# A change to a kernel

A Trainium2 kernel in raw Bass. Each change is traced through the code before it is run; then its result is given, and at the end why.

## The inputs

From the reference program:

~~~python
D_MODEL = 1024
BATCH = 1
SEQ = 512
DEPTH = 1
D_MIX = D_MODEL
ATTN_HEAD_DIM = 64
ATTN_HEADS = (D_MIX // 2) // ATTN_HEAD_DIM
ATTN_KV_HEADS = 2
ATTN_WIDTH = ATTN_HEADS * ATTN_HEAD_DIM
ATTN_KV_WIDTH = ATTN_KV_HEADS * ATTN_HEAD_DIM
WINDOW = 128
BLOCK = 128
ROPE_THETA = 10000.0
GLA_HEADS = 4
GLA_WIDTH = D_MIX - ATTN_WIDTH
GLA_DV = GLA_WIDTH // GLA_HEADS
GLA_DK = GLA_DV // 2
GLA_QK_WIDTH = GLA_HEADS * GLA_DK
GLA_GATE_RANK = 16
GLA_GATE_TAU = 16.0
GLA_CHUNK = 64
D_FF = 2816
PLE_DIM = 256
EPS = 1e-6
IN_SIZES = (ATTN_WIDTH, ATTN_KV_WIDTH, ATTN_KV_WIDTH,
            GLA_QK_WIDTH, GLA_QK_WIDTH, GLA_WIDTH, GLA_GATE_RANK, GLA_WIDTH)
D_IN = sum(IN_SIZES)
DEPTH_2 = 2
MEM_LEN = 256
BLOCK_Q = 128
CONV_W = 3
CONV_CH = D_MODEL // 2
DIFF_HEADS = 4
DIFF_HEAD_DIM = 64
DIFF_V_DIM = 2 * DIFF_HEAD_DIM
DIFF_QK = DIFF_HEADS * 2 * DIFF_HEAD_DIM
DIFF_WIDTH = DIFF_HEADS * DIFF_V_DIM
EVEN_IN = 3 * CONV_CH + 2 * DIFF_QK + DIFF_WIDTH
SB_HEADS = 16
def setup_inputs(seed=0):
    out = dict(first_inputs(seed))
    for name, value in second_inputs(seed + 1).items():
        if name != "x":
            out[name + "_2"] = value
    return out
def setup_inputs(seed=0):
    import zlib
    import numpy as np
    out = dict(_drawn_inputs(seed))
    spreads = {}
    factors = {'q_norm': 8.0,
     'k_norm': 7.386,
     'attn_sinks': 8.0,
     'ple_gate_norm': 4.704,
     'norm_xattn_2': 8.0,
     'norm_mem_2': 8.0,
     'norm_ffn_2': 3.997,
     'even_q_gain_2': 7.149,
     'even_k_gain_2': 7.4,
     'even_subln_2': 6.174,
     'x_q_gain_2': 8.0,
     'x_k_gain_2': 8.0}
    for name, (base, spread) in spreads.items():
        noise = np.random.default_rng([zlib.crc32(name.encode()), seed]).standard_normal(out[name].shape)
        drawn = base * np.exp(spread * noise) if base else spread * noise
        out[name] = __import__('jax').numpy.asarray(drawn.astype(out[name].dtype))
    for name, factor in factors.items():
        out[name] = (out[name] * factor).astype(out[name].dtype)
    return out
~~~

## The kernel

This version passes the check below. Parts that the changes do not touch are left out, as marked.

~~~python
from contextlib import ExitStack
import concourse.bass as bass
import numpy as np
from concourse import mybir
P = 128
SEQ = 512
D = 1024
KT = D // P
DFF = 2816
FT = DFF // P
EPS = 1e-6
NEG = -1e30
TILES = 16
SLAB = TILES * P
# ... lines 15 to 21 left out
GROUPS = [8, 8, 6]
DOWN = KT // 2
MLP_SLABS = sum(GROUPS) + DOWN * len(GROUPS)
# ... lines 25 to 42 left out
PIECES = 4
# ... lines 44 to 67 left out
def spread_quarters(steps):
    at, ends, i = {}, {}, 0
    for c, n in enumerate(steps):
# ... lines 71 to 83 left out
    at, out = 0, {}
# ... lines 85 to 88 left out
GAIN_SIZES = [("ffn1", KT), ("mix", KT), ("ffn2", KT), ("ple_gate", KT), ("ple", KT),
# ... lines 90 to 93 left out
GAIN, GAINS = column_map(GAIN_SIZES)
# ... lines 95 to 109 left out
def build(nc, wstream, gains, conv_w, lam_in, base, rope, later, gla_masks, alibi, gate_up,
          x_in, p_in, mem_in, out):
    ctx = ExitStack()
    with ctx:
        def sb(name, shape, dt=FP32, scope=ctx):
            return scope.enter_context(nc.sbuf_tensor(name, shape, dt))
        def sem(name):
            return ctx.enter_context(nc.semaphore(name))
# ... lines 118 to 124 left out
        w_hi = sb("w_hi", [P, 4, SLAB], FP32R)
# ... lines 126 to 165 left out
        w_raw = sb("w_raw", [P, 2, SLAB])
        ident = sb("ident", [P, P])[:]
        g_sb = sb("g_sb", [P, GAINS])
# ... lines 169 to 192 left out
        def gcol(name, k=0, n=1):
            return g_sb[:, GAIN[name] + k:GAIN[name] + k + n]
# ... lines 195 to 237 left out
            od_v = sb("od_v", [P, NB, D], FP32, s)
            od_mask = sb("od_mask", [P, 3, P], FP32, s)
            od_later = sb("od_later", [P, 3, P], FP32R, s)
            od_a = sb("od_a", [P, 2, TRI], FP32, s)
        ps = ctx.enter_context(nc.psum_tensor("ps", [P, 8, SEQ], FP32))
        w_landed = [sem(f"w_landed{i}") for i in range(2)]
        piece_landed = [[sem(f"piece_landed{c}{q}") for q in range(PIECES)] for c in range(2)]
        piece_hi_ready = sem("piece_hi_ready")
        piece_ready = sem("piece_ready")
        half_done = sem("half_done")
        half_kept = sem("half_kept")
        w_hi_ready = sem("w_hi_ready")
        w_ready = sem("w_ready")
        slab_done = sem("slab_done")
        acc_free = sem("acc_free")
        x_landed = [sem(f"x_landed{q}") for q in range(4)]
        base_landed = sem("base_landed")
        gains_landed = sem("gains_landed")
        op_used = sem("op_used")
        op_hi_ready = sem("op_hi_ready")
        op_ready = sem("op_ready")
        h_ready = sem("h_ready")
        scaled_ready = sem("scaled_ready")
        sil_ready = sem("sil_ready")
        tap_ready = sem("tap_ready")
        conv_ready = sem("conv_ready")
        xsq_ready = sem("xsq_ready")
        xsq_used = sem("xsq_used")
        sums_cut = sem("sums_cut")
        sums_summed = sem("sums_summed")
# ... lines 268 to 284 left out
        ident_ready = sem("ident_ready")
# ... lines 286 to 323 left out
        mem_ready = sem("mem_ready")
        head_half = sem("head_half")
        z_done = sem("z_done")
        sp_ready = sem("sp_ready")
        softplus_cut = sem("softplus_cut")
        later_ready = sem("later_ready")
        arg_ready = sem("arg_ready")
        a_made = sem("a_made")
        stick_ready = sem("stick_ready")
        o_read = sem("o_read")
        aux = {k: sem("landed_" + k) for k in
               ["m1_c", "gup", "gl_mask", "p", "bias", "lam", "mem0", "mem1", "taps0", "taps1", "od_mask"]}
# ... lines 336 to 341 stand in the diff
            if AT_MIX1 + MIX1_SLABS <= c < AT_MIX1 + MIX1_SLABS + DOWN:
                return [5, 0, 2, 5][c - AT_MIX1 - MIX1_SLABS]
            if AT_EVEN + EVEN_FIRST <= c < AT_EVEN + EVEN_SLABS:
                return 2
            if c == AT_EVEN + EVEN_SLABS:
                return 6
            return 2 * (c % 2)
        def acc(c, j):
            return ps[:, pair_of(c) + j, :]
        def acc_rows(c):
            b = pair_of(c)
            return ps[:, b:b + 2, :].rearrange("p b (r n) -> p (b r) n", r=2)
        def scores_of(it, j, w):
            return ps[:, 4 + 2 * (it % 2) + j, 0:w]
        def piece_of_slab(tile, q):
            n = KT // PIECES * P
            return tile.rearrange("p (j q n) -> p j q n", j=2, q=PIECES, n=n)[:, :, q, :]
# ... lines 359 to 396 left out
            return pair_of(AT_ODD + ODD_SLABS - 1) + t % 2
        def unit_parts(t, u):
            at, w = UNIT_AT[u], UNIT_COLUMNS[u]
            if u == 0 and t % 2 == 0:
                tiles = (od_s_even, od_hi_even, od_lo_even)
            else:
                tiles = (od_s, od_hi, od_lo)
            return [tile[:, :, at:at + w] for tile in tiles]
        def head_sums():
            return ps[:, 4:6, 256:512]
        def spread(ap, n):
            return ap.unsqueeze(1).to_broadcast([ap.shape[0], n, ap.shape[1]])
# ... lines 409 to 416 stand in the diff
                             x_in[:, 2 * q * SEQ:(2 * q + 2) * SEQ]).then_inc(x_landed[q], 16)
            for q in range(PIECES):
                sp.dma_start(piece_of_slab(w_raw[:, 1, :], q), piece_of_slab(wstream[1], q)
                             ).then_inc(piece_landed[1][q], 16)
            sp.dma_start(base_in[:, 0:3 * P], base).then_inc(base_landed, 16)
            pairs = (SLABS - 2) // 2
            with sp.Fori(0, pairs) as i:
                for c in range(2):
                    sp.wait_ge(w_ready, 2 * i + (c + 1))
                    sp.dma_start(w_raw[:, c, :],
                                 wstream[bass.ds(2 * i + (c + 2), 1)].rearrange("a p n -> (a p) n")
                                 ).then_inc(w_landed[c], 16)
            for s in range(2 + 2 * pairs, SLABS):
                sp.wait_ge(w_ready, s - 1)
                sp.dma_start(w_raw[:, s % 2, :], wstream[s]).then_inc(w_landed[s % 2], 16)
            for d in range(DOWN - 1):
                sp.wait_ge(acc_free, SLABS - DOWN + d + 3)
                sp.dma_start(out[:, 2 * d * SEQ:(2 * d + 2) * SEQ],
                             x[:, 2 * d:2 * d + 2, :].rearrange("p k n -> p (k n)")).then_inc(out_written, 16)
            for j in range(2):
                k = KT - 2 + j
                if j:
                    sp.wait_ge(acc_free, SLABS + 2)
                else:
                    sp.wait_ge(half_kept, 1)
                sp.dma_start(out[:, k * SEQ:(k + 1) * SEQ], x[:, k, :]).then_inc(out_written, 16)
            sp.wait_ge(out_written, 16 * (DOWN + 1))
        @block.gpsimd
        def _(pool):
            for t in range(5):
                pool.wait_ge(rs_used, t + 1)
                if t >= 3:
                    pool.wait_ge(rot_read, t - 2)
                for a in range(4):
                    to, of = slice(32 * a, 32 * a + 32), slice(32 * (a ^ 1), 32 * (a ^ 1) + 32)
                    pool.dma_start(swapped(t)[to, :], rotated_tile(t)[of, :]).then_inc(rot_ready[t], 16)
        @block.tensor
        def _(pe):
            n = {"cut": 0, "cuts": 0, "op": 0, "h": 0, "sq": 0, "job": 0, "it": 0, "xsq": 0, "norm": 0, "pair": 0}
            mm_ = nc.tensor.matmul
            def start_slab(c, off=0):
                pe.wait_ge(w_ready, off + (c + 1))
# ... lines 459 to 465 stand in the diff
                    if pieces and k % 2 == 0:
                        if k < KT - 2:
                            pe.wait_ge(piece_ready, (PIECES - 1) * c + k // 2 + 1)
                        else:
                            start_slab(c)
                    if wait is not None:
                        pe.wait_ge(wait[0], wait[1] + (k + 1))
                    for j in js:
                        o, w = acc(c, j)[:, 0:cols], slice((j * kt + k) * P, (j * kt + k + 1) * P)
                        mm_(o, w_hi[:, c % 4, w], hi[:, k, 0:cols], start=(k == 0), stop=False)
                        mm_(o, w_hi[:, c % 4, w], lo[:, k, 0:cols], start=False, stop=False)
# ... lines 477 to 483 stand in the diff
                start_slab(c)
                wh = w_hi[:, c % 4, :].rearrange("p (k n) -> p k n", k=KT)
                wl = w_lo[:, c % 4, :].rearrange("p (k n) -> p k n", k=KT)
                for r in range(NB):
                    o = acc_rows(c)[:, r, 0:cols]
                    for k in range(KT):
                        xh, xl = op_hi[:, k, r * P:(r + 1) * P], op_lo[:, k, r * P:(r + 1) * P]
                        mm_(o, xh, wh[:, k, 0:cols], start=(k == 0), stop=False)
                        mm_(o, xl, wh[:, k, 0:cols], start=False, stop=False)
                        mm = mm_(o, xh, wl[:, k, 0:cols], start=False, stop=(k == KT - 1))
                    if r == NB - 1:
# ... lines 495 to 497 left out
            def sum_squares(tiles, mat=ones, cols=SEQ, bank=None):
                if n["job"] >= 2:
                    pe.wait_ge(rs_ready, n["job"] - 1)
                bank = JOB_BANKS[n["job"] % 2] if bank is None else bank
# ... lines 502 to 507 left out
            def sum_cut(mat, parts, bank, count=1, cols=SEQ):
# ... lines 509 to 512 left out
                for i, part in enumerate(parts):
# ... lines 514 to 517 left out
            def sum_rows(cols=SEQ, in_parts=True):
                n["xsq"] += KT
                if n["norm"]:
                    pe.wait_ge(rs_x_ready, n["norm"])
                if n["job"]:
                    pe.wait_ge(rs_ready, n["job"])
                if in_parts:
                    n["cuts"] += 1
                    pe.wait_ge(sums_cut, n["cuts"])
                    for i, part in enumerate(sums_parts()):
                        mm = mm_(ps[:, SS, :], ones_r, part, start=(i == 0), stop=(i == 1))
                else:
                    pe.wait_ge(xsq_used, n["xsq"])
                    mm = mm_(ps[:, SS, 0:cols], ones, sums[:, 0:cols], start=True, stop=True)
                if cols < SEQ:
                    for b in range(cols // P):
                        mm = mm_(ps[:, 5, b:b + 1], sums[:, b * P:(b + 1) * P], ones[:, 0:1],
                                 start=True, stop=True)
                mm.then_inc(sums_summed, 1)
                n["norm"] += 1
# ... lines 538 to 545 left out
            def by_halves(c, kt, half, hi=h_hi, lo=h_lo, last=False):
                start_slab(c)
                for j in range(2):
                    for k in range(kt):
                        o, w = acc(c, j), slice((j * kt + k) * P, (j * kt + k + 1) * P)
                        mm_(o, w_hi[:, c % 4, w], hi[:, k, :], start=(k == 0), stop=False)
                        mm_(o, w_hi[:, c % 4, w], lo[:, k, :], start=False, stop=False)
                        mm = mm_(o, w_lo[:, c % 4, w], hi[:, k, :], start=False, stop=(k == kt - 1))
                        if last and j and k < kt - 1:
                            mm.then_inc(op_used, 1)
                    mm.then_inc(slab_done if j else half, 1)
            def embeddings(c):
                start_slab(c)
                pe.wait_ge(p_cut, 2)
                for o in range(KT):
                    if o >= 5:
                        pe.wait_ge(emb_kept, o - 4)
                    for k in range(2):
                        w = slice((o * 2 + k) * P, (o * 2 + k + 1) * P)
                        mm_(emb_bank(o), w_hi[:, c % 4, w], pl_hi[:, k, :], start=(k == 0), stop=False)
                        mm_(emb_bank(o), w_hi[:, c % 4, w], pl_lo[:, k, :], start=False, stop=False)
# ... lines 567 to 574 stand in the diff
                            by_halves(c + d, size, half_done)
                        else:
# ... lines 577 to 592 stand in the diff
                down(at + 24 + GROUPS[2] + emb, GROUPS[2], 0, n["h"] + 16, emb)
                n["op"] += KT
                n["h"] += FT
            def project(at, memory=False, first=0):
                for d in range(first, DOWN):
                    to_features(at + d, wait=(op_ready, n["op"]) if d == 0 else None, last=(d == DOWN - 1))
                    if memory and d == 1:
                        sum_rows(MEM, in_parts=False)
                n["op"] += KT
            def quarter_features(c, q, halves_first=False):
                if q == 0:
                    start_slab(c)
                j, upper = (q % 2, q // 2) if halves_first else (q // 2, q % 2)
                for k in range(KT // 2 * upper, KT // 2 * (upper + 1)):
                    w = slice((j * KT + k) * P, (j * KT + k + 1) * P)
                    mm_(acc(c, j), w_hi[:, c % 4, w], op_hi[:, k, :], start=(k == 0), stop=False)
                    mm_(acc(c, j), w_hi[:, c % 4, w], op_lo[:, k, :], start=False, stop=False)
# ... lines 610 to 614 left out
            def eighth_features(c, e):
# ... lines 616 to 618 left out
                for k in range(2 * (e % 4), 2 * (e % 4) + 2):
                    w = slice((j * KT + k) * P, (j * KT + k + 1) * P)
                    mm_(acc(c, j), w_hi[:, c % 4, w], op_hi[:, k, :], start=(k == 0), stop=False)
                    mm_(acc(c, j), w_hi[:, c % 4, w], op_lo[:, k, :], start=False, stop=False)
# ... lines 623 to 625 left out
            def eighth_positions(c, e):
# ... lines 627 to 629 left out
                wh = w_hi[:, c % 4, :].rearrange("p (k n) -> p k n", k=KT)
# ... lines 631 to 639 left out
            def attention(slabs, items, score_parts, p_blocks, outputs, turn_banks, between, scored=None, late=()):
                i0, N, T = n["it"], len(items), len(turn_banks)
                pe.wait_ge(rs_used, n["job"])
                for i in range(N + 3):
                    if i < N:
                        if i >= 2:
                            pe.wait_ge(e_ready, i0 + i - 1)
                        if scored is not None:
                            scored(i)
                        parts = score_parts(i, *items[i])
                        for o, l, r, _ in parts:
                            mm_(o, l, r, start=True, stop=False, skip_group_check=True)
                        for o, _, _, bias in parts:
                            mm = mm_(o, ident_r[:], bias, start=False, stop=True, skip_group_check=True)
                        mm.then_inc(s_ready, 1)
                    if i not in late:
                        between(i)
                    if 2 <= i <= N + 1:
                        pe.wait_ge(p_ready, i0 + i - 1)
                        if i == 2:
                            pe.wait_ge(acc_free, slabs + 2)
                        if i - 2 >= T:
                            pe.wait_ge(pt_copied, i0 + i - 1 - T)
                        for b, src in enumerate(p_blocks(i0 + i - 2, *items[i - 2])):
                            mm = nc.tensor.transpose(ps[:, turn_banks[(i - 2) % T], b * P:(b + 1) * P], src, ident)
                        mm.then_inc(pt_ready, 1)
                    if i >= 3:
                        pe.wait_ge(pt_copied, i0 + i - 2)
                        outputs(i0 + i - 3, *items[i - 3])
# ... lines 669 to 674 stand in the diff
            sum_rows()
            to_features(c + 1)
            for t in range(2):
                sum_cut(halves_r, mix_parts(t), JOB_BANKS[n["job"] % 2])
            to_features(c + 2, js=(0,))
            for t in range(2):
                sum_cut(halves_r, mix_parts(t), JOB_BANKS[n["job"] % 2])
            to_positions(c + 3, P + RANK)
            sum_cut(halves_r, mix_parts(0), JOB_BANKS[n["job"] % 2])
            def turn_ranks():
                pe.wait_ge(glr_ready, 1)
                for b in range(NB):
# ... lines 687 to 696 left out
            to_features(c + 5)
# ... lines 698 to 722 left out
            pe.wait_ge(ident_ready, 1)
# ... lines 724 to 789 left out
            def half_features(c, upper):
                for k in range(KT // 2 * upper, KT // 2 * (upper + 1)):
# ... lines 792 to 797 left out
                    for j in range(2):
                        o, w = acc(c, j), slice((j * KT + k) * P, (j * KT + k + 1) * P)
                        mm_(o, w_hi[:, c % 4, w], op_hi[:, k, :], start=(k == 0), stop=False)
                        mm_(o, w_hi[:, c % 4, w], op_lo[:, k, :], start=False, stop=False)
# ... lines 802 to 813 left out
            for d in range(2, DOWN):
                to_features(c + d, last=(d == DOWN - 1))
            n["op"] += KT
            mlp(AT_MLP2, True)
            to_features(AT_PLE, wait=(op_ready, n["op"]))
            sum_rows()
            for d in range(1, DOWN - 1):
                to_features(AT_PLE + d)
# ... lines 822 to 824 left out
            for d in range(4):
                to_features(c + d, wait=(op_ready, n["op"]) if d == 0 else None,
                            between=sum_rows if d == 1 else None)
# ... lines 828 to 852 left out
            def out_tile(c, k, first=False, last=False):
                pe.wait_ge(op_ready, n["op"] + DIFF_OPERANDS.index(k) + 1)
                for j in range(2):
                    o, w = acc(c, j), slice((j * KT + k) * P, (j * KT + k + 1) * P)
                    mm_(o, w_hi[:, c % 4, w], op_hi[:, k, :], start=first, stop=False)
                    mm_(o, w_hi[:, c % 4, w], op_lo[:, k, :], start=False, stop=False)
# ... lines 859 to 905 left out
            sum_rows(MEM, in_parts=False)
            project(out_slab, first=2)
            def cross(at, layer):
# ... lines 909 to 911 left out
                def project_keys(h):
# ... lines 913 to 918 left out
                    for k in range(KT):
                        if h == 0:
                            pe.wait_ge(mem_ready, KT * layer + k + 1)
                        for j in range(2):
                            o, w = ps[:, keys, j * MEM:(j + 1) * MEM], slice((j * KT + k) * P, (j * KT + k + 1) * P)
                            mm_(o, w_hi[:, c % 4, w], cr_mhi[:, k, :], start=(k == 0 and j == 0), stop=False,
                                skip_group_check=True)
                            mm_(o, w_hi[:, c % 4, w], cr_mlo[:, k, :], start=False, stop=False,
# ... lines 927 to 930 left out
                def project_values(h, rows=(0, 1)):
# ... lines 932 to 938 left out
                    wh = w_hi[:, c % 4, :].rearrange("p (k n) -> p k n", k=KT)
# ... lines 940 to 949 left out
                def out_part(j, tiles):
                    c = at + CROSS_SLABS
                    for k in tiles:
                        pe.wait_ge(op_ready, n["op"] + k + 1)
                        w = slice((j * KT + k) * P, (j * KT + k + 1) * P)
                        mm_(acc(c, j), w_hi[:, c % 4, w], op_hi[:, k, :], start=(k == 0), stop=False)
                        mm_(acc(c, j), w_hi[:, c % 4, w], op_lo[:, k, :], start=False, stop=False)
# ... lines 957 to 962 left out
                for h in range(4):
                    if h == 0:
                        to_features(at + QUERY_SLABS[h], wait=(op_ready, n["op"]), between=sum_rows)
                        sum_cut(ones_r, key_parts(), query_bank(n["job"]), 2, MEM)
                    else:
                        to_features(at + QUERY_SLABS[h])
# ... lines 969 to 1031 left out
                for d in range(1, DOWN):
                    to_features(at + CROSS_SLABS + d, last=(d == DOWN - 1))
# ... lines 1034 to 1036 left out
            for d in range(8):
                to_features(AT_ODD + d, wait=(op_ready, n["op"]) if d == 0 else None)
                if d == 0:
                    sum_rows()
# ... lines 1041 to 1056 left out
            def stick_exponent(t, u):
                pe.wait_ge(softplus_cut, 3 * t + u + 1)
                for j in range(2):
                    _, hi, lo = unit_parts(t, u)
# ... lines 1061 to 1063 left out
                    for kb in UNITS[u]:
                        z = block_at(kb)[1]
                        for b in range(kb + 1, NB):
                            (of, at), w = block_at(b), SEQ - b * P
                            a0 = z + (b - kb) * P
                            _, hi, lo = unit_parts(t, of)
# ... lines 1070 to 1109 left out
        def _(act):
# ... lines 1111 to 1114 left out
            def high(c, off=0, half=0):
                if c >= SLABS:
                    return
                act.wait_ge(w_landed[c % 2], 16 * half + 16 * (c // 2))
                if c >= 4:
                    act.wait_ge(slab_done, off + (c - 3))
                elif c == 3:
                    act.wait_ge(slab_done, off + 1)
                f_(w_hi[:, c % 4, :], w_raw[:, c % 2, :], ACT.Copy).then_inc(w_hi_ready, 1)
# ... lines 1124 to 1132 left out
            def square_made(src, slab=None):
                if slab is not None:
# ... lines 1135 to 1139 left out
            def inverse_rms(size, cols=SEQ, tiles=1, bank=None, src=None):
# ... lines 1141 to 1144 left out
                bank = JOB_BANKS[n["job"] % 2] if bank is None else bank
                o = rs[:, n["job"] % 2, 0:cols]
                if src is None:
# ... lines 1148 to 1159 left out
            def norm_x(name, at, early):
                def high_part(k):
                    f_(op_hi[:, k, :], x[:, k, :], ACT.Copy, scale=gcol(name, k)).then_inc(op_hi_ready, 1)
                def updated(k):
                    if at:
                        act.wait_ge(acc_free, at - DOWN + k // 2 + 3)
                    else:
                        act.wait_ge(x_landed[k // 2], 16)
# ... lines 1168 to 1172 left out
                if at:
                    high(at + 2)
# ... lines 1175 to 1191 left out
            def inverse_rms_x(row=rs_x, columns=None):
# ... lines 1193 to 1195 left out
                if columns is not None:
# ... lines 1197 to 1200 left out
                for dst, _ in pairs:
                    ins = f_(dst, dst, ACT.Exp, scale=-0.5)
                ins.then_inc(rs_x_ready, 1)
            def mlp(at, conv=False, emb=False):
                def up(c, f, i):
                    high(c + 3, 12 * i, 6 * i)
                    finish_up(c, f, i)
                def finish_up(c, f, i):
                    if conv:
                        act.wait_ge(scaled_ready, 8 * i + (n["h"] + f + 1))
                        act.wait_ge(h_ready, 8 * i + (n["h"] + f))
                        for j in range(2):
                            if j:
                                act.wait_ge(acc_free, 12 * i + (c + 3))
                            tap = cw[:, bass.ds(8 * i + f, 1), j, 2:3].rearrange("p a b -> p (a b)")
                            f_(conv_buf[:, j, :], u_buf[:, j, :], ACT.Copy, scale=tap).then_inc(tap_ready, 1)
                        act.wait_ge(conv_ready, 8 * i + (n["conv"] + f + 1))
                        f_(sil[:, c % 2, :], conv_buf[:, 0, :], ACT.Silu).then_inc(sil_ready, 1)
                    else:
                        act.wait_ge(scaled_ready, 8 * i + (n["h"] + f + 1))
                        f_(sil[:, c % 2, :], sil[:, c % 2, :], ACT.Silu).then_inc(sil_ready, 1)
# ... lines 1222 to 1236 stand in the diff
                    high(AT_EMB + 3)
                    for o in range(KT):
                        if o < KT - 1:
                            act.wait_ge(emb_done, o + 1)
                        else:
                            act.wait_ge(slab_done, AT_EMB + 1)
                        square_sum(emb_bank(o))
                        if o < KT - 1:
                            f_(pl_e[:, o, :], emb_bank(o), ACT.Copy).then_inc(emb_kept, 1)
                    high(AT_EMB + 4)
                    high(AT_EMB + 5)
                    inverse_rms_x(rs_emb)
                    high(AT_EMB + 6)
                else:
                    down(at + 24 + GROUPS[2], 0, DOWN - 1)
# ... lines 1252 to 1262 left out
            def exponentials(it, s, width, sinks=None, ring=3):
                act.wait_ge(m_ready, it + 1)
                st = 10 * (it % 3)
                for j in range(2):
# ... lines 1267 to 1269 left out
                    if sinks is not None:
# ... lines 1271 to 1288 left out
            def attention(N, exps, copies, c, between, beside={}, ahead={}):
                i0 = n["it"]
                for i in range(N + 2):
                    if i in ahead:
                        ahead[i]()
                    if i < N:
                        exps(i0 + i, i)
                    if i - 1 in between:
                        high(c + between[i - 1] + 3)
                    if i in beside:
                        beside[i]()
                    if i >= 2:
                        copies(i0 + i - 2, i - 2)
                n["it"] += N
            def high_piece(c, q):
# ... lines 1304 to 1321 stand in the diff
            f_(sums_r[:].rearrange("p a n -> p (a n)"), base_in[:, P:3 * P], ACT.Copy).then_inc(ident_ready, 1)
            high(2)
            mlp(AT_MLP1)
            norm_x("mix", AT_MIX1, True)
            load("m1_c", m1_c[:], rope)
            load("gup", m1_gup[:], gate_up)
            c = AT_MIX1
            high(c + 3)
            inverse_rms_x()
            for t in range(2):
                square_made(m1_q[:, t, :], c)
            high(c + 4)
# ... lines 1334 to 1337 left out
            high(c + 5)
# ... lines 1339 to 1345 left out
            high(c + 6)
# ... lines 1347 to 1349 left out
            high(c + 7)
            act.wait_ge(z_ready, 2)
            sp = sq[:].rearrange("p a n -> p (a n)")
            f_(sp, m1_la[:].rearrange("p a n -> p (a n)"), ACT.Abs).then_inc(a_step, 1)
            done(a_step)
            f_(sp, sp, ACT.Exp, scale=-1.0).then_inc(a_step, 1)
            done(a_step)
            f_(sp, sp, ACT.Ln, bias=1.0).then_inc(soft_ready, 1)
            high(c + 8)
# ... lines 1359 to 1378 left out
            attention(len(SLIDE_ITEMS), slide_exps,
                      lambda it, i: copy_turned(it, m1_pt, 4 * P if SLIDE_ITEMS[i][1] else 2 * P, [2]),
                      c, {}, {16: lambda: high(c + 11)},
                      {4: to_start, 6: lambda: to_end(0), 7: lambda: to_end(1), 9: lambda: high(c + 9),
                              11: lambda: high(c + 10), 13: lambda: level_exp(1)})
# ... lines 1384 to 1413 left out
            for d in range(-1, DOWN - 1):
                high(AT_MIX1 + MIX1_SLABS + d + 3)
# ... lines 1416 to 1419 left out
            high(AT_PLE + 3)
# ... lines 1421 to 1428 left out
            for d in range(DOWN - 1):
                gate(2 * d)
                gate(2 * d + 1)
                if d < DOWN - 2:
                    high(AT_PLE + d + 4)
# ... lines 1434 to 1438 left out
            high(AT_EVEN + 2)
# ... lines 1440 to 1458 left out
            high(c + 3)
# ... lines 1460 to 1464 left out
            for d in range(1, 5):
                for t in range(2 * d - 2, 2 * d):
                    square_made(ev_q[:, t, :] if t < 4 else ev_k[:, t - 4, :], c + d - 1)
                high(c + d + 3)
                for t in range(2):
                    inverse_rms(64)
            high(c + 5 + 3)
# ... lines 1472 to 1478 left out
            def memory_and_weights():
                load_memory(0)
                high(AT_EVEN + EVEN_SLABS + 2)
# ... lines 1482 to 1491 left out
            high(AT_EVEN + EVEN_SLABS + 3)
            high(AT_EVEN + EVEN_SLABS + 4)
            high(AT_EVEN + EVEN_SLABS + 5)
            inverse_rms_x(rs_mem, rs_col[:, NB:NB + 2])
            def cross(at, layer):
# ... lines 1497 to 1502 left out
                high(at + 3)
                inverse_rms_x()
                square_keys(0)
                high(at + 4)
                high(at + 5)
                for h in range(4):
# ... lines 1509 to 1514 left out
                    high(at + QUERY_SLABS[h] + 4)
                i0, N = n["it"], len(CROSS_ITEMS)
                for i in range(N + 1):
# ... lines 1518 to 1530 left out
                    if i - 1 in CROSS_ENDS:
                        high(at + CROSS_ENDS[i - 1] + 4)
# ... lines 1533 to 1537 left out
                for d in range(1, DOWN - 1):
                    high(at + CROSS_SLABS + d + 3)
# ... lines 1540 to 1546 left out
            for d in range(12):
                high(AT_ODD + d + 3)
# ... lines 1549 to 1553 left out
            def soft(t, u):
                buf, _, _ = unit_parts(t, u)
# ... lines 1556 to 1573 left out
            high(AT_ODD + ODD_SLABS + 3)
            act.wait_ge(stick_ready, PAIRS)
            memory_high(1)
            for d in range(1, DOWN - 1):
                high(AT_ODD + ODD_SLABS + d + 3)
# ... lines 1579 to 1584 left out
        def _(dve):
# ... lines 1586 to 1627 left out
            def cut_sums():
                hi, lo = sums_parts()
                v.tensor_copy(hi, sums[:]).then_inc(v_step, 1)
                done(v_step)
                v.tensor_tensor(lo, sums[:], hi.bitcast(FP32), ALU.subtract).then_inc(sums_cut, 1)
                done(sums_cut)
# ... lines 1634 to 1649 left out
            def norm_x(name, update, early=False, ahead=None):
# ... lines 1651 to 1663 left out
                if ahead is not None:
# ... lines 1665 to 1667 left out
                cut_sums()
# ... lines 1669 to 1673 left out
            def head_norm(tiles, gains_, cols=SEQ):
                for i, (tile, g) in enumerate(zip(tiles, gains_)):
                    apply(tile, tile, g, cols, last=(i == len(tiles) - 1))
            def onto_x(c, d, off=0, half=1.0):
                dve.wait_ge(slab_done, off + (c + 1))
# ... lines 1679 to 1687 left out
            def keep(c, dsts, scale=None):
                dve.wait_ge(slab_done, c + 1)
                for j, dst in enumerate(dsts):
                    rows = dst.shape[0]
                    if scale is None:
# ... lines 1693 to 1705 left out
            def low(c, off=0):
                if c >= SLABS:
                    return
                dve.wait_ge(w_hi_ready, off + (c + 1))
                v.tensor_tensor(w_lo[:, c % 4, :], w_raw[:, c % 2, :], w_hi[:, c % 4, :].bitcast(FP32),
                                ALU.subtract).then_inc(w_ready, 1)
            def update_and_norm(c, name, scale=1.0, early=False, first=0, beside=None, ahead=None):
                for d in range(DOWN - 1):
                    onto_x(c + d, d, 0, scale)
                    if d >= first:
                        low(c + d + 3)
                    if beside is not None:
# ... lines 1718 to 1720 left out
                if name is None:
# ... lines 1722 to 1731 left out
            def mlp(at, name, conv=False, scale=0.5, emb=False):
                def up(c, f, i):
                    dve.wait_ge(slab_done, 12 * i + (c + 1))
                    if conv:
                        v.tensor_tensor(u_buf[:, 0, :], acc(c, 0), rs_x[:], ALU.mult).then_inc(scaled_ready, 1)
                        done(scaled_ready)
                        v.tensor_tensor(u_buf[:, 1, :], acc(c, 1), rs_x[:], ALU.mult).then_inc(acc_free, 1)
                        done(acc_free)
                        for j in range(2):
                            dve.wait_ge(tap_ready, 16 * i + (n["taps"] + 2 * f + j + 1))
                            buf, u = conv_buf[:, j, :], u_buf[:, j, :]
                            w1, w0 = (cw[:, bass.ds(8 * i + f, 1), j, t:t + 1].rearrange("p a b -> p (a b)")
                                      for t in (1, 0))
                            v.scalar_tensor_tensor(buf[:, 1:SEQ], u[:, 0:SEQ - 1], w1, buf[:, 1:SEQ],
                                                   ALU.mult, ALU.add).then_inc(v_step, 1)
                            done(v_step)
                            v.scalar_tensor_tensor(buf[:, 2:SEQ], u[:, 0:SEQ - 2], w0, buf[:, 2:SEQ],
                                                   ALU.mult, ALU.add).then_inc(v_step if j else conv_ready, 1)
                            done(v_step if j else conv_ready)
                        value = conv_buf[:, 1, :]
                    else:
                        v.tensor_tensor(sil[:, c % 2, :], acc(c, 0), rs_x[:], ALU.mult).then_inc(scaled_ready, 1)
                        done(scaled_ready)
                        v.tensor_tensor(tmp[:], acc(c, 1), rs_x[:], ALU.mult).then_inc(acc_free, 1)
                        done(acc_free)
                        value = tmp[:]
                    dve.wait_ge(sil_ready, 8 * i + (n["h"] + f + 1))
                    v.tensor_tensor(tmp[:], sil[:, c % 2, :], value, ALU.mult).then_inc(v_step, 1)
                    done(v_step)
                    slot = f % 8
                    v.tensor_copy(h_hi[:, slot, :], tmp[:]).then_inc(v_step, 1)
                    done(v_step)
                    v.tensor_tensor(h_lo[:, slot, :], tmp[:], h_hi[:, slot, :].bitcast(FP32),
# ... lines 1765 to 1787 stand in the diff
                n["taps"] += 2 * FT if conv else 0
                if emb:
                    for o in range(KT):
                        add_squares(o)
                    cut_sums()
                    v.tensor_copy(pl_e[:, KT - 1, :], emb_bank(KT - 1)).then_inc(acc_free, 1)
                    done(acc_free)
                    low(AT_EMB + 3)
                update_and_norm(at + 24 + GROUPS[2] + emb, name, scale, early=True,
                                beside=beside_down if emb else None)
            def memory_low(layer):
                for k in range(KT):
# ... lines 1800 to 1806 left out
            def maxima(it, width, sinks=None):
# ... lines 1808 to 1812 left out
                if sinks is None:
# ... lines 1814 to 1818 left out
            def probabilities(it, s, width, sinks=False, lam=None, ring=3):
# ... lines 1820 to 1828 left out
                if lam is None:
# ... lines 1830 to 1840 left out
            def attention(N, maxs, probs, outs, c, between, ends, beside={}, outs_first=False):
                i0 = n["it"]
                for i in range(N + 4):
# ... lines 1844 to 1851 left out
                    if i - 1 in ends:
                        low(c + ends[i - 1] + 3)
                    if i in ends:
                        between(ends[i])
# ... lines 1856 to 1860 left out
            v.memset(stat[:, 37:38], 0.0).then_inc(acc_free, 1)
            done(acc_free)
            def low_piece(c, q):
                if q < PIECES - 1:
                    dve.wait_ge(piece_hi_ready, (PIECES - 1) * c + q + 1)
                else:
                    dve.wait_ge(w_hi_ready, c + 1)
                v.tensor_tensor(piece_of_slab(w_lo[:, c, :], q), piece_of_slab(w_raw[:, c, :], q),
                                piece_of_slab(w_hi[:, c, :].bitcast(FP32), q), ALU.subtract
                                ).then_inc(piece_ready if q < PIECES - 1 else w_ready, 1)
            dve.wait_ge(gains_landed, 16)
            for q in range(PIECES):
# ... lines 1873 to 1882 stand in the diff
            use_rs_x()
            cos, sin = m1_c[:, 0:SEQ], m1_c[:, SEQ:2 * SEQ]
            def rotated(t):
                tile = rotated_tile(t)
                dve.wait_ge(rot_ready[t], 64)
                v.tensor_tensor(tmp[:], swapped(t), sin, ALU.mult).then_inc(rot_read, 1)
                done(rot_read)
                v.tensor_tensor(tile, tile, cos, ALU.mult).then_inc(v_step, 1)
                done(v_step)
                v.tensor_tensor(tile, tile, tmp[:], ALU.add).then_inc(v_step, 1)
                done(v_step)
            keep(c, [m1_q[:, 0, :], m1_q[:, 1, :]])
            low(c + 3)
# ... lines 1896 to 1901 left out
            low(c + 4)
# ... lines 1903 to 1924 left out
            low(c + 5)
# ... lines 1926 to 1933 left out
            low(c + 6)
# ... lines 1935 to 1946 left out
            low(c + 7)
# ... lines 1948 to 2015 left out
            attention(len(SLIDE_ITEMS),
# ... lines 2017 to 2019 left out
                      {0: lambda: keep(c + 5, [m1_gq[:, 0, :], m1_gq[:, 1, :]], scale=64 ** -0.5), 4: from_start, 5: lambda: low(c + 8), 7: lambda: keep_values(0),
                       9: from_end, 10: lambda: gl_decays(1), 12: lambda: low(c + 9), 15: lambda: keep_values(1),
                       16: lambda: low(c + 10), 17: lambda: low(c + 11), 18: lambda: gl_scaled_queries(1), 19: lambda: gl_scaled_keys(1)}, outs_first=True)
# ... lines 2023 to 2069 left out
            low(c + 12)
# ... lines 2071 to 2085 left out
            low(AT_PLE + 2)
            use_rs_x()
            low(AT_PLE + 3)
# ... lines 2089 to 2103 left out
            for d in range(DOWN - 1):
# ... lines 2105 to 2110 left out
                if d < DOWN - 2:
                    low(AT_PLE + 4 + d)
# ... lines 2113 to 2125 left out
            cut_sums()
            low(AT_EVEN + 2)
# ... lines 2128 to 2163 left out
            for d in range(5):
# ... lines 2165 to 2176 left out
                low(c + d + 3)
            keep_rows(c + 5, ev_v[:, :, 256:512])
            low(c + 8)
# ... lines 2180 to 2231 left out
            low(AT_EVEN + EVEN_SLABS + 2)
# ... lines 2233 to 2235 left out
            def cross(of, at, layer):
# ... lines 2237 to 2262 left out
                def first_keys():
# ... lines 2264 to 2266 left out
                    low(at + 2)
                update_and_norm(of, f"x{layer}", ahead=first_keys)
                keep_values(0)
                low(at + 3)
                use_rs_x()
                low(at + 4)
# ... lines 2273 to 2278 left out
                low(at + 5)
                for h in range(4):
# ... lines 2281 to 2286 left out
                    low(at + QUERY_SLABS[h] + 4)
                i0, N = n["it"], len(CROSS_ITEMS)
                for i in range(N + 3):
# ... lines 2290 to 2324 left out
                    if i - 1 in CROSS_ENDS:
                        low(at + CROSS_ENDS[i - 1] + 4)
# ... lines 2327 to 2331 left out
            low(AT_ODD + 2)
            use_rs_x()
            for d in range(4):
                keep(AT_ODD + d, [od_q[:, 2 * d, :], od_q[:, 2 * d + 1, :]], scale=0.125)
                low(AT_ODD + d + 3)
                if d == 1:
                    rs_to_columns()
            for d in range(4):
                keep(AT_ODD + 4 + d, [od_k[:, 2 * d, :], od_k[:, 2 * d + 1, :]])
                low(AT_ODD + d + 7)
# ... lines 2342 to 2354 left out
            for d in range(4):
                if d == 3:
                    low(AT_ODD + 14)
                    softplus(0, 0)
                keep_rows(AT_ODD + 8 + d, od_v[:, :, d * 256:(d + 1) * 256])
                if d < 3:
                    low(AT_ODD + d + 11)
# ... lines 2362 to 2401 left out
def _mlp(up_a, up_b, down):
# ... lines 2403 to 2405 left out
    for size in GROUPS:
# ... lines 2407 to 2434 left out
def lay_out(i):
# ... lines 2436 to 2465 left out
    def conv(l):
        up = i["ffn_w_up_2"][l]
        return _mlp(up[:, :DFF], up[:, DFF:], i["ffn_w_down_2"][l])
# ... lines 2469 to 2492 left out
    gains = np.concatenate([cols[name] for name, _ in GAIN_SIZES], axis=1)
# ... lines 2494 to 2496 left out
    return {
        "wstream": np.stack(slabs), "gains": gains, "conv_w": taps,
# ... lines 2499 to 2503 left out
def kernel(**inputs):
# ... lines 2505 to 2512 left out
    build(nc, args["wstream"], args["gains"], args["conv_w"], args["lam"], args["base"], args["rope"],
# ... lines 2514 to 2518 left out
~~~

## The check

Each version is built for the chip and then run in the instruction-level simulator with its race detector on. The run must end, and the outputs must be finite and agree with the reference within bounds. A version can fail by a data race, a semaphore race, a deadlock, NaN or inf, wrong values, a read of memory that it has not written, or a refusal by the build. The simulator fills memory that was never written with NaN and refuses most reads of bytes that still belong to an earlier tile.

## Change 1, to the kernel above

~~~diff
--- before.py
+++ after.py
@@ -336,6 +336,8 @@
         out_written = sem("out_written")
         SS = 4
         JOB_BANKS = [4, 7]
+        SUM_AT = 4
+        WARMING = 10
         def pair_of(c):
             if AT_MIX1 + MIX1_FIRST <= c < AT_MIX1 + MIX1_FIRST + 2:
                 return 0
@@ -409,8 +411,9 @@
         block = ctx.enter_context(nc.Block())
         @block.sync
         def _(sp):
-            sp.dma_start(g_sb[:], gains).then_inc(gains_landed, 16)
-            for q in range(4):
+            for k in range(2):
+                sp.dma_start(x[:, k, :], x_in[:, k * SEQ:(k + 1) * SEQ]).then_inc(x_landed[0], 16)
+            for q in range(1, PIECES):
                 sp.dma_start(piece_of_slab(w_raw[:, 0, :], q), piece_of_slab(wstream[0], q)
                              ).then_inc(piece_landed[0][q], 16)
                 sp.dma_start(x[:, 2 * q:2 * q + 2, :].rearrange("p k n -> p (k n)"),
@@ -459,7 +462,7 @@
                 same = pair_of(c) == pair_of(c - 1)
                 pe.wait_ge(acc_free, off + (c + (2 if same else 1)))
             def to_features(c, off=0, hi=op_hi, lo=op_lo, kt=KT, cols=SEQ, wait=None, last=False,
-                            pieces=False, js=(0, 1), between=None):
+                            pieces=False, js=(0, 1), between=None, between_at=1):
                 if not pieces:
                     start_slab(c, off)
                 for k in range(kt):
@@ -477,7 +480,7 @@
                         mm = mm_(o, w_lo[:, c % 4, w], hi[:, k, 0:cols], start=False, stop=(k == kt - 1))
                     if last and k < kt - 1:
                         mm.then_inc(op_used, 1)
-                    if between is not None and k == 1:
+                    if between is not None and k == between_at:
                         between()
                 mm.then_inc(slab_done, 1)
             def to_positions(c, cols=256, beside={}):
@@ -567,8 +570,8 @@
                         mm = mm_(emb_bank(o), w_lo[:, c % 4, w], pl_hi[:, k, :], start=False, stop=(k == 1))
                     mm.then_inc(emb_done if o < KT - 1 else slab_done, 1)
             def mlp(at, emb=False):
-                def up(c, off=0, wait=None, pieces=False):
-                    to_features(c, off, wait=wait, pieces=pieces)
+                def up(c, off=0, wait=None, pieces=False, between=None):
+                    to_features(c, off, wait=wait, pieces=pieces, between=between, between_at=SUM_AT)
                 def down(c, size, off, h, emb=False):
                     for d in range(DOWN):
                         if c + d == SLABS - 1:
@@ -577,16 +580,22 @@
                             to_features(c + d, off, h_hi, h_lo, size, wait=(h_ready, h) if d == 0 else None)
                         if emb and d == 0:
                             sum_rows()
+                def sum_first():
+                    pe.wait_ge(ident_ready, 1)
+                    sum_rows()
                 up(at, wait=(op_ready, n["op"]), pieces=(at == 0))
                 if at == 0:
-                    pe.wait_ge(ident_ready, 1)
-                sum_rows(in_parts=(at > 0))
+                    up(at + 1, pieces=True, between=sum_first)
+                else:
+                    sum_rows()
+                    up(at + 1)
                 with pe.Fori(0, 2) as i:
-                    for f in range(1, 8):
+                    for f in range(2, 8):
                         up(at + f, 12 * i)
                     down(at + 8, 8, 12 * i, 8 * i + n["h"])
-                    up(at + 12, 12 * i)
-                for f in range(1, GROUPS[2]):
+                    for f in range(2):
+                        up(at + 12 + f, 12 * i)
+                for f in range(2, GROUPS[2]):
                     up(at + 24 + f)
                 if emb:
                     embeddings(AT_EMB)
@@ -669,6 +678,9 @@
                     if i in late:
                         between(i)
                 n["it"] += N
+            pe.wait_ge(piece_hi_ready, 1)
+            for _ in range(WARMING):
+                mm_(ps[:, 7, 0:2 * P], w_hi[:, 0, 0:P], w_hi[:, 0, 0:2 * P], start=True, stop=True)
             mlp(AT_MLP1)
             c = AT_MIX1
             to_features(c, wait=(op_ready, n["op"]))
@@ -1222,15 +1234,20 @@
                 def down(c, i, slabs=DOWN):
                     for d in range(slabs):
                         high(c + d + 3, 12 * i, 6 * i)
-                high(at + 3)
+                if at:
+                    high(at + 3)
                 inverse_rms_x()
+                if not at:
+                    high(at + 3)
                 finish_up(at, 0, 0)
+                up(at + 1, 1, 0)
                 with act.Fori(0, 2) as i:
-                    for f in range(1, 8):
+                    for f in range(2, 8):
                         up(at + f, f, i)
                     down(at + 8, i)
-                    up(at + 12, 8, i)
-                for f in range(1, GROUPS[2]):
+                    for f in range(2):
+                        up(at + 12 + f, 8 + f, i)
+                for f in range(2, GROUPS[2]):
                     up(at + 24 + f, 16 + f, 0)
                 logs_and_exps()
                 if emb:
@@ -1304,18 +1321,21 @@
                 act.wait_ge(piece_landed[c][q], 16)
                 f_(piece_of_slab(w_hi[:, c, :], q), piece_of_slab(w_raw[:, c, :], q), ACT.Copy
                    ).then_inc(piece_hi_ready if q < PIECES - 1 else w_hi_ready, 1)
+            act.dma_start(piece_of_slab(w_raw[:, 0, :], 0), piece_of_slab(wstream[0], 0)
+                          ).then_inc(piece_landed[0][0], 16)
+            act.dma_start(g_sb[:], gains).then_inc(gains_landed, 16)
             logs_and_exps()
             for q in range(PIECES):
                 high_piece(0, q)
                 if q == 0:
                     act.wait_ge(gains_landed, 16)
-                act.wait_ge(x_landed[q], 16)
                 for k in range(2 * q, 2 * q + 2):
+                    act.wait_ge(x_landed[q], 16 if q else 16 * (k + 1))
                     f_(op_hi[:, k, :], x[:, k, :], ACT.Copy, scale=gcol("ffn1", k)).then_inc(op_hi_ready, 1)
+            for q in range(PIECES):
+                high_piece(1, q)
                 for k in range(2 * q, 2 * q + 2):
                     square_sum(x[:, k, :])
-            for q in range(PIECES):
-                high_piece(1, q)
             act.wait_ge(base_landed, 16)
             f_(ident, base_in[:, 0:P], ACT.Copy)
             f_(ident_r[:], base_in[:, 0:P], ACT.Copy)
@@ -1765,23 +1785,29 @@
                                     ALU.subtract).then_inc(h_ready, 1)
                     done(h_ready)
                 low(at + 2)
-                low(at + 3)
+                if at:
+                    low(at + 3)
                 use_rs_x()
                 up(at, 0, 0)
+                if not at:
+                    low(at + 3)
+                up(at + 1, 1, 0)
+                low(at + 4)
                 per = {v_step: 8 * (5 if conv else 2) + DOWN, acc_free: 8 + DOWN, h_ready: 8,
                        scaled_ready: 8, conv_ready: 8}
                 with dve.Fori(0, 2) as i:
                     mine.enter(i, per)
-                    for f in range(1, 8):
+                    for f in range(2, 8):
                         up(at + f, f, i)
                         low(at + f + 3, 12 * i)
                     for d in range(DOWN):
                         onto_x(at + 8 + d, d, 12 * i, scale)
                         low(at + 8 + d + 3, 12 * i)
-                    up(at + 12, 8, i)
-                    low(at + 12 + 3, 12 * i)
+                    for f in range(2):
+                        up(at + 12 + f, 8 + f, i)
+                        low(at + 12 + f + 3, 12 * i)
                 mine.leave(2)
-                for f in range(1, GROUPS[2]):
+                for f in range(2, GROUPS[2]):
                     up(at + 24 + f, 16 + f, 0)
                     low(at + 24 + f + 3)
                 n["h"] += FT
@@ -1873,10 +1899,11 @@
                 low_piece(0, q)
                 for k in range(2 * q, 2 * q + 2):
                     low_part("ffn1", k)
+            for q in range(PIECES):
+                low_piece(1, q)
                 for k in range(2 * q, 2 * q + 2):
                     add_squares(k)
-            for q in range(PIECES):
-                low_piece(1, q)
+            cut_sums()
             mlp(AT_MLP1, "mix")
             c = AT_MIX1
             low(c + 2)
~~~

### Trace

1. The hunks, in order.
- Constants `SUM_AT = 4` and `WARMING = 10`.
- SP: the gains load and piece 0 of slab 0 leave this queue. `x` tiles 0 and 1 become two DMAs, both on `x_landed[0]`; q = 1..3 stay.
- `to_features`: `between_at`.
- PE `mlp`: slabs `at` and `at + 1` are peeled, loops run f = 2..7 then two ups at `at + 12 + f`, and `sum_rows` for at = 0 moves inside slab 1 and reads the cut parts.
- PE start: ten matmuls into bank 7 from `w_hi[:, 0]`.
- ACT `mlp`: the same peel, with `high(3)` after `inverse_rms_x` for at = 0.
- ACT start: two DMAs, a new wait on `x_landed[0]`, and squares interleaved with slab 1 pieces.
- DVE `mlp`: the same peel.
- DVE start: the same interleave, plus `cut_sums()`.

2. SP loads of x. The loop `for k in range(2)` issues `x[:, 0, :]` and then `x[:, 1, :]`, each with `.then_inc(x_landed[0], 16)`. No wait stands between the two, so both are in flight together. The reader is `act.wait_ge(x_landed[q], 16 if q else 16 * (k + 1))`: 16 for k = 0 and 32 for k = 1. Does reaching 16 mean that tile 0 landed? Each tile spans 128 partitions, so it spreads over 16 engines, and each engine posts its own +1. If engines 0 to 7 finish both tiles while engines 8 to 15 have finished neither, the count is 8 + 8 = 16. Tile 0 then still lacks engines 8 to 15, and the wait passes. The Trainium skill's page on DMA bandwidth and descriptors says exactly this: two DMAs in flight sharing one semaphore let the lower wait pass on the later DMA's early completions, so each in-flight slot needs its own semaphore. The strong ordering of the increments holds per SDMA engine, not across the sixteen, so one queue does not help.

3. Is there another guard before `f_(op_hi[:, 0, :], x[:, 0, :], ...)`? ACT before it waits on `piece_landed[0][0]` (its own DMA) and `gains_landed` (its own DMA). Neither concerns `x`. The wait at 16 can therefore be met by different increments, and the read of `x[:, 0, :]` is not ordered behind its DMA. The wait at 32 for k = 1 is sound, since 32 is the total. For q = 1..3 one DMA per semaphore is sound.

4. The moved DMAs: `piece_landed[0][0]` and `gains_landed` each get one +16, from ACT's queue. Before, SP gave them the same total. `high_piece(0, 0)` and DVE's `dve.wait_ge(gains_landed, 16)` still wait on full counts. ACT issues both before its first wait, so nothing there can block them.

5. Warming matmuls. Piece 0 by `piece_of_slab` has n = 256, hence columns 0:256 and 1024:1280 of the slab. The operands `w_hi[:, 0, 0:P]` and `w_hi[:, 0, 0:2 * P]` lie in 0:256, written by `high_piece(0, 0)`, whose increment is the first on `piece_hi_ready`. Wait 1 covers them. The output is 256 fp32 columns in one bank, 7, each with `start=True`. Slabs 0 and 1 use banks 0 to 3 and the sum uses bank 4. The next write of `w_hi` slot 0 is `high(4)`, behind `slab_done` of at least 1, which PE posts after these matmuls.

6. PE at = 0: can slab 1 deadlock on its own sum? Slab 1 has `pieces=True`: k = 0, 2, 4 wait for `piece_ready` 4, 5, 6, and k = 6 calls `start_slab(1)`. Pairs are 0 and 2, so that waits for `acc_free` 2. The DVE memset gives 1, and `up(0)` gives the second, which needs `rs_x`, hence `sums_summed`. `sum_first` runs after k = 4, before the k = 6 wait, so the chain closes. Had it been at k = 6 or 7, it would hang; it is not.

7. `sum_first` waits for `ident_ready` and `sums_cut` 1. DVE's new `cut_sums()` stands after its add loop, and both sides count one more cut, so later numbers match. ACT reaches `ident_ready` after its squares. Its `high_piece(1, q)` then squares 2q and 2q + 1 match DVE's `low_piece(1, q)` then adds. For q = 3 DVE waits for `w_hi_ready` 2, posted by `high_piece(1, 3)` before the last squares. No cycle is visible. The place of `sums_parts()` is left out, so aliasing there cannot be settled.

8. ACT and DVE peel, at = 0. ACT: `inverse_rms_x`, `high(3)` (`slab_done` 1), `finish_up(0)`, `up(1)` with `high(4)`, which needs `w_landed[0]` 32. Slab 4's load waits for `w_ready` 3, supplied by `low(2)`, which DVE issues first. DVE: `up(0)`, `low(3)`, `up(1)`, `low(4)`. `up(1)` needs `slab_done` 2, and PE can give it as in step 6.

9. Loop counts. First trip: lows 5..10, 11..14, then 15 and 16. Second trip starts at 17 and ends at 28; the tail begins at 24 + 2 + 3 = 29. ACT's highs are the same numbers. Each trip makes 6 + 2 = 8 `h_ready`, and `acc_free` 8 + 4, agreeing with `per`. Slots for f = 8, 9 are 0 and 1. DVE writes them only after `onto_x` of the fourth down slab waited for its `slab_done`, so PE has finished reading h. The second trip has f = 2..7 in slots 2..7, and the last group reads slots 0..5, with 16 and 17 made in the loop's tail.

10. For at > 0, PE keeps `sum_rows()` between slabs `at` and `at + 1`, and ACT and DVE keep `high(at + 3)` and `low(at + 3)` in their old place. Conv tap indices run 0, 1, 2..9, 10..17, 18..21, once each.

11. Weighing. The reordered counts close. What stays open is `x_landed[0]`: two unordered +16 DMAs and a wait at 16 for the first. That is met at the start of the run, on ACT's first read of `x`, and the detector judges it by order rather than by timing. The forecast is a semaphore race; the unsynchronised read of `x[:, 0, :]` would be its data-race face. A detector treating one queue's DMAs as finishing in order would let it through.

Verdict before the run: it fails with a semaphore race (chance of passing: 13 in 100).

### Result

The version failed with a semaphore race.

~~~text
SemaphoreRace: Activation (I-11053) waits for semaphore $118 x_landed0 >= 16, which can be met by SP (I-52) (incremented it to 16) and also by SP (I-53) (incremented it to 32): on hardware the wait may pass after either.
~~~

## Trying a fix

Step 2 found this fault. `x_landed0` is the semaphore there, I-52 and I-53 are the two SP loads of `x` tiles 0 and 1, and I-11053 is the ACT wait for 16 at k = 0. Each load needs its own semaphore; one joint load would undo the split.

~~~diff
--- before.py
+++ after.py
@@ -251,5 +251,5 @@
         slab_done = sem("slab_done")
         acc_free = sem("acc_free")
-        x_landed = [sem(f"x_landed{q}") for q in range(4)]
+        x_landed = [sem(f"x_landed{q}") for q in range(PIECES + 1)]
         base_landed = sem("base_landed")
         gains_landed = sem("gains_landed")
@@ -413,5 +413,5 @@
         def _(sp):
             for k in range(2):
-                sp.dma_start(x[:, k, :], x_in[:, k * SEQ:(k + 1) * SEQ]).then_inc(x_landed[0], 16)
+                sp.dma_start(x[:, k, :], x_in[:, k * SEQ:(k + 1) * SEQ]).then_inc(x_landed[k * PIECES], 16)
             for q in range(1, PIECES):
                 sp.dma_start(piece_of_slab(w_raw[:, 0, :], q), piece_of_slab(wstream[0], q)
@@ -1331,5 +1331,5 @@
                     act.wait_ge(gains_landed, 16)
                 for k in range(2 * q, 2 * q + 2):
-                    act.wait_ge(x_landed[q], 16 if q else 16 * (k + 1))
+                    act.wait_ge(x_landed[PIECES if k == 1 else q], 16)
                     f_(op_hi[:, k, :], x[:, k, :], ACT.Copy, scale=gcol("ffn1", k)).then_inc(op_hi_ready, 1)
             for q in range(PIECES):
~~~

Tile 0 stays on `x_landed[0]`, tile 1 moves to `x_landed[4]`, and each wait for 16 now counts the whole of one DMA. ACT still waits before its first read of each tile. The patch takes one more semaphore, and the total cannot be counted over the left-out lines. A left-out wait on `x_landed[0]` or an alias of `sums_parts()` could still show a second fault; the printed counts close, so a pass is likelier. Chance of passing: 79 in 100.

The patched version passed the check.

The run confirms that the lower wait now has a single source and that the build accepts one more semaphore; the patched version was not run on a chip. The patch cures the fault and keeps the split. "Each load needs its own semaphore" is too strong: an SP wait between the loads would order them too, at the cost of their overlap. If `norm_x` were ever called with `at` 0, its `x_landed[k // 2]` would miss tile 1.

## Why change 1 failed

A DMA's 16 is made of increments from engines that finish independently, so a wait below the total of two DMAs in flight on one semaphore proves neither of them complete. The rule is on the Trainium skill's page on DMA bandwidth and descriptors.

Before the change one DMA brought tiles 0 and 1, so 16 on `x_landed[0]` was its whole count.

On a chip, `op_hi[:, 0, :]` could be made from partitions of `x` that have not landed, giving wrong values; the skill page reports stale partitions from this pattern on trn2. For this kernel that is not run.

The trace in hindsight. The forecast was right; steps 2 and 3 decided it. Step 5 is wrong that `high(4)` is the next write of `w_hi` slot 0: `high_piece(0, 1)` to `high_piece(0, 3)` write it earlier, but in other columns than the warming matmuls read, so its conclusion stands. Step 6 lets `up(0)` give the second `acc_free`, which the print does not support: the conv path's wait for `c + 3` after slab c and the last wait for `SLABS + 2` count two increments beyond one per slab, and the lines just before the memset are left out. Its claim that the sum at k = 6 or 7 would hang is therefore unsupported. Step 7's doubt about `sums_parts()` cannot be settled from the print, but the patched version passed with the peel, the `cut_sums()` and the warming matmuls unchanged, so in the simulator the code that steps 4 to 10 cleared ran without a fault. Step 11's data-race face was not reported.

To carry over. When a change splits one DMA into two and lets a reader start on the first, check that the first DMA has its own semaphore, or that the second is issued only after a wait for the first's full count; two DMAs in flight together on one semaphore support only a wait for their total.
